# A change to a kernel

A Trainium2 kernel in raw Bass. Each change is traced through the code before it is run; then its result is given, and at the end why.

## The inputs

From the reference program:

~~~python
D_MODEL = 1024
BATCH = 1
SEQ = 512
DEPTH = 2
HEAD_DIM = 64
RET_HEADS = 4
RET_DK = 64
RET_DV = 128
DIL_HEADS = 4
SB_HEADS = 4
MIX_WIDTH = RET_HEADS * RET_DV + DIL_HEADS * HEAD_DIM + SB_HEADS * HEAD_DIM
IN_SIZES = (RET_HEADS * RET_DK, RET_HEADS * RET_DK, RET_HEADS * RET_DV, RET_HEADS * RET_DV,
            DIL_HEADS * HEAD_DIM, DIL_HEADS * HEAD_DIM, DIL_HEADS * HEAD_DIM,
            SB_HEADS * HEAD_DIM, SB_HEADS * HEAD_DIM, SB_HEADS * HEAD_DIM)
IN_WIDTH = sum(IN_SIZES)
D_FF = 2816
BLOCK = 128
RET_CHUNK = 128
WINDOWS = (128, 512, 2048)
DILATIONS = (1, 4, 16)
ROPE_THETA = 10000.0
ALPHA = (2.0 * DEPTH) ** 0.25
BETA = (8.0 * DEPTH) ** -0.25
LN_EPS = 1e-5
GN_EPS = 1e-6
FFN_RES = 0.5
N_MOD = 9
ROT_DIM = HEAD_DIM // 4
ROPE_THETA_2 = 500000.0
A_HEADS = (D_MODEL // 2) // (2 * HEAD_DIM)
B_HEADS = (D_MODEL // 2) // HEAD_DIM
KV_LORA = D_MODEL // 4
IDX_HEADS = 4
IDX_DIM = 64
TOPK_MAX = 256
QBLOCK = 128
C_WIDTH = D_MODEL // 2
CONV_W = 3
def setup_inputs(seed=0):
    out = dict(first_inputs(seed))
    for name, value in second_inputs(seed + 1).items():
        if name != "x":
            out[name + "_2"] = value
    return out
def setup_inputs(seed=0):
    import zlib
    import numpy as np
    out = dict(_drawn_inputs(seed))
    spreads = {}
    factors = {'g_xattn_2': 8.0,
     'g_mem_2': 5.845,
     'gq_x_2': 8.0,
     'gk_x_2': 8.0,
     'lam_q1_2': 6.734,
     'lam_q2_2': 6.533,
     'g_kv_b_2': 5.274,
     'gq_b_2': 8.0,
     'gk_b_2': 8.0,
     'g_kidx_2': 3.614,
     'pool_scale_2': 3.533}
    for name, (base, spread) in spreads.items():
        noise = np.random.default_rng([zlib.crc32(name.encode()), seed]).standard_normal(out[name].shape)
        drawn = base * np.exp(spread * noise) if base else spread * noise
        out[name] = __import__('jax').numpy.asarray(drawn.astype(out[name].dtype))
    for name, factor in factors.items():
        out[name] = (out[name] * factor).astype(out[name].dtype)
    return out
~~~

## The kernel

This version passes the check below. Parts that the changes do not touch are left out, as marked.

~~~python
from contextlib import ExitStack
import numpy as np
import concourse.bass as bass
from concourse import mybir
F32 = mybir.dt.float32
F32R = mybir.dt.float32r
I32 = mybir.dt.int32
ALU = mybir.AluOpType
ACT = mybir.ActivationFunctionType
AXX = mybir.AxisListType.X
P = 128
S = 512
D = 1024
NT = D // P
ALPHA = 4.0 ** 0.25
NEG = -1e30
TAKEN = -3e38
MAGIC = 12582912.0
TWO_PI = 6.283185307179586
C1 = 6.28125
C2 = float(np.float32(TWO_PI - C1))
# ... lines 22 to 27 stand in the diff
    at = 0
    for name, n in (("c", 8), ("b_ada", 144), ("ln_gain", 48), ("ln_bias", 48), ("g_mix", 16),
                    ("g_xattn", 16), ("g_mem", 16), ("g_mlp", 16), ("gq_x", 2), ("gk_x", 2),
                    ("gq_a", 1), ("gk_a", 1), ("gq_b", 1), ("gk_b", 1), ("g_kidx", 1),
                    ("g_sub_a", 1), ("g_kv_b", 2), ("conv_w", 12), ("pool_scale", 4),
                    ("lam", 4)):
        VEC[name] = (at, n)
# ... lines 35 to 37 left out
SEMS = ["pe", "act", "dve", "pool", "st0", "st1", "st2", "cc", "vec", "x", "c1", "c2", "a0", "a1", "a2", "a3", "a4", "a5", "a6", "a7", "misc", "mem", "out"]
def flat(ws):
    for w in ws:
        if w is None:
            continue
        if isinstance(w, list):
# ... lines 44 to 46 left out
class Queue:
# ... lines 48 to 50 left out
    def __call__(self, waits, fn, sig=True, sem=None):
# ... lines 52 to 56 left out
        if sig and sem is None:
            self.n += 1
        if self.eng is not None:
# ... lines 60 to 62 left out
            if sem is not None:
# ... lines 64 to 70 left out
    def done(self, *tokens):
        self.w = list(tokens)
        self.busy = False
class Ring:
    def __init__(self, aps):
        self.slots, self.i = [Slot(a) for a in aps], 0
    def free(self):
        return sum(not s.busy for s in self.slots)
    def get(self, first=None):
        for _ in self.slots:
            i = self.i % len(self.slots)
            s = self.slots[i]
            self.i += 1
            if not s.busy and i < (first or len(self.slots)):
                break
        assert not s.busy
        s.busy = True
        return s
class Prog:
    def __init__(self, nc, dram, out, plan, mem, tag):
        self.nc, self.dram, self.out, self.plan, self.tag = nc, dram, out, plan, tag
# ... lines 92 to 100 left out
        self.HH = mem["HH"]
        self.HL = mem["HL"]
# ... lines 103 to 122 left out
        self.c2 = mem["c2"]
# ... lines 124 to 132 left out
        self.strict = mem["strict"]
# ... lines 134 to 139 left out
        self.order = []
        self.banks = Ring([b[:, :] for b in self.psum[0:6]])
        self.held = Ring([b[:, :] for b in self.psum[6:8]])
        self.tmp = Ring([self.TMP[:, i, :] for i in range(self.TMP.shape[1])])
# ... lines 144 to 147 left out
        self.taken = 0
        self.nload = 0
        self.nsplit = 0
        self.stage_w = {}
        self.landed = {}
# ... lines 153 to 155 left out
        self.base = []
        self.fill = []
        self.hfree = []
        self.ada_acc, self.ada_sum = None, None
        self.every, self.since, self.age = 0, 0, 0
        self.bg, self.active, self.depth, self.spare = [], [], 5, 0
    def alloc(self, ctx, name, shape, dt=F32):
        self.nalloc += 1
        return ctx.enter_context(self.nc.sbuf_tensor(f"{name}_{self.tag}{self.nalloc}", shape, dt))
    def more_tmp(self, ctx, n):
        t = self.alloc(ctx, "xt", [P, n, S])
        new = [Slot(t[:, i, :]) for i in range(n)]
        for x in new:
            x.w = self.base
        self.tmp.slots.extend(new)
        return new
    def less_tmp(self, new):
        assert not any(x.busy for x in new)
        self.tmp.slots = [x for x in self.tmp.slots if x not in new]
    def barrier(self):
        self.base = [(q.key, q.n) for q in (self.pe, self.act, self.dve, self.pool) if q.n]
    def load(self, key, dst, src, waits=()):
        n = self.ndma.get(key, 0) + 1
        self.ndma[key] = n
        self.sp(list(waits), lambda e: e.dma_start(dst, src), sem=key)
        return (key, 16 * n)
    def issue(self, j):
        if j >= len(self.plan):
            return
        name, idx, raw = self.plan[j]
        src = self.dram[name][idx]
        n = src.shape[-1]
# ... lines 188 to 194 stand in the diff
        self.nw += 1
# ... lines 196 to 205 stand in the diff
        self.issue(j + self.NS)
    def take(self, name, idx, raw=False):
        j = self.taken
        self.taken += 1
        self.order.append((name, idx, raw))
        if self.plan is None:
            a = self.WH[:, 0, :]
            if raw:
                return j, self.STAGE[:, 0, :], [], 0
            self.ada_step()
            return j, a, a, [], 0
        assert self.plan[j] == (name, idx, raw)
# ... lines 218 to 224 stand in the diff
                break
            if self.plan[i][2]:
                if i > j:
                    done -= 1
                continue
            if i > j and (i not in self.landed):
                break
            if i >= self.nsplit:
                self.split(i)
                self.nsplit = i + 1
        wh, wl, toks, ws = self.split_of[j]
        self.ada_step()
        return j, wh, wl, toks, ws
    def release(self, ch, token):
        self.age += 1
        if self.age == 2:
            self.ada_flush()
        if self.plan is not None:
            self.wslot[ch[-1]] = [token]
    def release_raw(self, ch, token):
        if self.plan is not None:
            self.stage_w[ch[0]] = [token]
            self.issue(ch[0] + self.NS)
    def mm(self, waits, out, lhsT, rhs, start=True, stop=True, sig=False):
        return self.pe(waits, lambda e: e.matmul(out, lhsT, rhs, start=start, stop=stop,
                                                 skip_group_check=True), sig=sig)
    def mm3(self, waits, out, ah, al, bh, bl, start, stop, sig=False):
        self.mm(waits, out, ah, bh, start, False)
        self.mm([], out, ah, bl, False, False)
        return self.mm([], out, al, bh, False, stop, sig)
    def feat(self, ch, kt, nc_, t, X, xt, N=S, M=P, off=None):
        _, wh, wl, toks, _ = ch
        whv = wh[:, 0:kt * nc_].rearrange("p (k n) -> p k n", k=kt)
        wlv = wl[:, 0:kt * nc_].rearrange("p (k n) -> p k n", k=kt)
        a = t * P if off is None else off
        b = self.banks.get()
        for k in range(kt):
            tok = self.mm3([toks, xt[k], b.w], b.ap[0:M, 0:N], whv[:, k, a:a + M], wlv[:, k, a:a + M],
                           X[0][:, k, 0:N], X[1][:, k, 0:N], k == 0, k == kt - 1, sig=(k == kt - 1))
# ... lines 264 to 270 stand in the diff
            return
        _, wh, wl, toks, _ = ch
        whv = wh[:, 0:kt * 256].rearrange("p (k n) -> p k n", k=kt)
# ... lines 274 to 285 stand in the diff
    def toks(self, ch, kt, nc_, tiles, X, xt, cols=None, n=None, view=None):
        _, wh, wl, toks, _ = ch
        whv = wh[:, 0:kt * nc_].rearrange("p (k n) -> p k n", k=kt)
        wlv = wl[:, 0:kt * nc_].rearrange("p (k n) -> p k n", k=kt)
        c0, n = (0, nc_) if cols is None else cols
        b = self.banks.get()
        for q, i in enumerate(tiles):
            for k in range(kt):
                tok = self.mm3([toks, xt[k], b.w], b.ap[:, q * n:(q + 1) * n],
                               X[0][:, k, i * P:(i + 1) * P], X[1][:, k, i * P:(i + 1) * P],
                               whv[:, k, c0:c0 + n], wlv[:, k, c0:c0 + n],
                               k == 0, k == kt - 1, sig=(k == kt - 1 and i == tiles[-1]))
# ... lines 298 to 300 left out
    def parts(self, hi, lo, src, waits, lo_on=None, free=()):
        th = self.act([waits, list(free)], lambda e: e.activation(hi, src, ACT.Copy))
        q = lo_on or self.pool
        tl = q([waits, th, list(free)], lambda e: e.tensor_tensor(lo, src, hi.bitcast(F32), ALU.subtract))
        return [th, tl]
    def stat(self, b, col, step, src, tok, rhs, start, stop, n=1, tiles=4):
# ... lines 307 to 310 left out
    def rsqrt(self, src, n, eps, waits):
        y = self.yr.get()
        d, v, u, a, g, yy = self.dve, self.NV[:, 0:n], self.NU[:, 0:n], self.NA[:, 0:n], self.NG[:, 0:n], y.ap[:, 0:n]
        t = d([waits, (d.key, d.n)], lambda e: e.tensor_scalar(v, src, eps, None, ALU.add))
# ... lines 315 to 317 left out
        for _ in range(3):
# ... lines 319 to 322 left out
    def spread(self, y, cols, tok, ring=None, tiles=4):
# ... lines 324 to 329 left out
    def ada(self):
# ... lines 331 to 333 left out
        ch = self.take("w_ada", l * 36 + c, raw=True)
# ... lines 335 to 337 left out
        acc = self.ada_acc
        ts, last = self.ada_rows(w, c, acc, ch[2])
# ... lines 340 to 348 left out
    def ada_rows(self, w, c, acc, loaded):
# ... lines 350 to 360 left out
        ts = self.dve(t, lambda e: e.tensor_tensor(a0, a0, a1, ALU.add))
# ... lines 362 to 376 left out
        dst, bias = self.MOD[:, at:at + 2 * n], self.vec("b_ada", at, 2 * n)
# ... lines 378 to 381 left out
    def ada_first(self, n):
        with ExitStack() as ctx:
# ... lines 384 to 393 left out
            for c in (2, 3, 6, 7):
                if c % 2 == 0:
                    acc = self.tmp.get()
# ... lines 397 to 416 left out
    def vec(self, name, i=0, n=1):
        at = VEC[name][0] + i
        return self.VEC[:, at:at + n]
# ... lines 420 to 429 left out
        self.ht = self.to_h(lambda n: [t, tsh, self.x_t[n]], s.ap, sh)
# ... lines 431 to 434 left out
    def to_h(self, before, a, b):
        ht, prev = [], None
        for n in range(NT + 1):
            if n < NT:
                x, hi, q = self.XR[:, n, :], self.HH[:, n, :], self.tmp.get()
                w, an, bn = before(n), a[:, n:n + 1], b[:, n:n + 1]
                t1 = self.dve([w, self.hfree], lambda e: e.tensor_scalar(hi, x, an, bn, ALU.mult, ALU.add))
                t2 = self.act([w, q.w], lambda e: e.activation(q.ap, x, ACT.Identity, bias=bn, scale=an))
# ... lines 443 to 449 left out
            prev = (n, q, [t1, t2])
# ... lines 451 to 456 left out
    def update_gated(self, n, b, tok, s, ts):
        x, c = self.XR[:, n, :], s.ap[:, n:n + 1]
        t = self.dve([tok, ts, self.x_t[n]], lambda e: e.scalar_tensor_tensor(x, b.ap, c, x, ALU.mult, ALU.add))
        b.done(t)
        self.x_t[n] = t
    def update_plain(self, n, b, tok):
# ... lines 463 to 466 left out
    def layer_norm(self, l, idx, mean, nxt):
        gain, beta = self.vec("ln_gain", l * 24 + idx * 8, 8), self.vec("ln_bias", l * 24 + idx * 8, 8)
        s = self.small.get()
        A, B, AG, AB = (s.ap[:, 8 * i:8 * i + 8] for i in range(4))
        if nxt is not None:
# ... lines 472 to 474 left out
            ta = self.dve([t], lambda e: e.tensor_tensor(A, gain, AG, ALU.mult))
            tb = self.dve([t], lambda e: e.tensor_tensor(AB, beta, AG, ALU.mult))
            tb = self.dve([tb, tsh], lambda e: e.tensor_tensor(B, AB, sh, ALU.add))
            t1 = self.dve([ta, tb], lambda e: e.tensor_scalar(AG, gain, ALPHA, None, ALU.mult))
            t2 = self.dve([tb], lambda e: e.tensor_scalar(AB, beta, ALPHA, None, ALU.mult))
            small = [ta, tb, t1, t2]
        acc, ta = mean.w
        b = self.banks.get()
        tb_ = self.mm([ta, b.w], b.ap, self.col1024.to_broadcast([P, P]), acc.ap, sig=True)
        acc.done(tb_)
        rd, sq = [], []
        for n in range(NT):
            x = self.XR[:, n, :]
            td = self.dve([tb_, self.x_t[n]], lambda e: e.tensor_tensor(x, x, b.ap, ALU.subtract))
# ... lines 489 to 492 left out
            q = self.tmp.get()
            ts = self.act([td, q.w], lambda e: e.activation(q.ap, x, ACT.Square))
            rd.append([td, ts])
            sq.append([q, ts])
            if n in (1, 3):
                self.fold(self.pool, sq, n)
        self.fold(self.dve, sq, 7)
        var = self.held.get()
        for i, n in enumerate((1, 3, 7)):
# ... lines 502 to 507 stand in the diff
        y.done(tb_)
        last = []
        def scaled(n):
            x = self.XR[:, n, :]
            t = self.dve([tb_, rd[n]], lambda e: e.tensor_tensor(x, x, b.ap, ALU.mult))
            b.done(t)
            return [t, small] if nxt is not None else t
        if nxt is not None:
            self.ht = self.to_h(scaled, A, B)
        else:
            sq = []
            for n in range(NT):
                x, g, c, q = self.XR[:, n, :], gain[:, n:n + 1], beta[:, n:n + 1], self.tmp.get()
# ... lines 521 to 535 left out
            sums = Slot(None)
            sums.w = sq[7]
            return sums
        if nxt is not None:
            for n in range(NT):
                x, g, c = self.XR[:, n, :], AG[:, n:n + 1], AB[:, n:n + 1]
                self.x_t[n] = self.act([self.ht[n], small], lambda e: e.activation(x, x, ACT.Identity, bias=c, scale=g))
                last.append(self.x_t[n])
        s.done(*last)
    def square_of(self, stats, tiles):
        tv = None
        for n in tiles:
            x, q = self.XR[:, n, :], self.tmp.get()
# ... lines 549 to 552 left out
    def fold(self, eng, sq, n):
        (q, t), (r, u) = sq[n], sq[n - 1]
        sq[n][1] = eng([t, u], lambda e: e.tensor_tensor(q.ap, q.ap, r.ap, ALU.add))
        r.done(sq[n][1])
    def rms_norm(self, name, l, sums=None, meanwhile=None):
        if sums is None:
            sums = Slot(None)
            self.square_of(sums, range(NT))
        acc, ta = sums.w
# ... lines 562 to 567 stand in the diff
            meanwhile[0]()
        b, tb = self.spread(y.ap, range(4), t)
        y.done(tb)
        self.ht = []
        for n in range(NT):
            x, g, q = self.XR[:, n, :], self.vec(name, l * 8 + n), self.tmp.get()
            t = self.dve([tb, q.w, self.x_t[n], self.vec_t], lambda e: e.scalar_tensor_tensor(q.ap, x, g, b.ap, ALU.mult, ALU.mult))
            self.ht.append(self.parts(self.HH[:, n, :], self.HL[:, n, :], q.ap, [t],
                                      self.dve if n % 2 else self.pool, self.hfree))
            q.done(*self.ht[n])
        b.done(t)
        if meanwhile:
            meanwhile[1]()
    def ffn(self, kind, names, l, groups, update, mean):
        H = (self.HH, self.HL)
        self.barrier()
        base = self.base
        sums = Slot(None)
        with ExitStack() as ctx:
            A = [(self.alloc(ctx, "ah", [P, 8, S], F32R), self.alloc(ctx, "al", [P, 8, S], F32R)) for _ in range(2)]
            afree = [base, base]
            up_n = names["n_up"]
            for gi, (g0, G) in enumerate(groups):
                AH, AL = A[gi % 2]
                at = []
                for m in range(G // 2):
                    idx = l * up_n + g0 // 2 + m
                    if kind == "swiglu":
# ... lines 596 to 604 left out
                        for t in range(2):
                            b, tok = self.feat(ch, 8, 256, t, H, self.ht)
                            q, ts = sl[t]
                            ta = self.dve([tok, ts], lambda e, q=q, b=b: e.tensor_tensor(q.ap, q.ap, b.ap, ALU.mult))
# ... lines 609 to 613 left out
                    else:
                        ch = self.take(names["up"], idx)
                        for t, (b, tok) in enumerate(self.feat2(ch, 8, H, self.ht, gi == 0 and m == 0)):
# ... lines 617 to 619 left out
                            ta = self.dve([ts], lambda e, q=q: e.tensor_tensor(q.ap, q.ap, q.ap, ALU.mult))
# ... lines 621 to 642 left out
    def mean_of(self, sums, tiles):
        for n in tiles:
            x = self.XR[:, n, :]
            if n == 0:
                sums.w = [self.tmp.get(6)]
            elif n == 1:
                a = sums.w[0]
                sums.w.append(self.pool([self.x_t[0], self.x_t[1], a.w], lambda e: e.tensor_tensor(
                    a.ap, self.XR[:, 0, :], x, ALU.add)))
            else:
                a, t = sums.w
                q = self.dve if n == NT - 1 else self.pool
                sums.w[1] = q([self.x_t[n], t], lambda e: e.tensor_tensor(a.ap, a.ap, x, ALU.add))
    def square_of(self, sums, tiles):
        for n in tiles:
            x, q = self.XR[:, n, :], self.tmp.get()
            ts = self.act([self.x_t[n], q.w], lambda e: e.activation(q.ap, x, ACT.Square))
            if n == 0:
                sums.w = [q, ts]
            else:
                a, t = sums.w
# ... lines 664 to 676 stand in the diff
            if mean:
                last = c == NT // per - 1
                f = self.mean_of if mean == "ln" else self.square_of
                f(sums, done if last else done[:-2])
                done = done[-2:]
        self.hfree = [tok]
        return sums
    def copy_out(self, dst, b, tok, waits=(), scale=None, q=None, src=None):
        src = b.ap if src is None else src
        q = q or self.act
        if q is self.act:
            if scale is None:
                t = q([tok, list(waits)], lambda e: e.activation(dst, src, ACT.Copy))
            else:
                t = q([tok, list(waits)], lambda e: e.activation(dst, src, ACT.Copy, scale=scale))
        else:
            t = q([tok, list(waits)], lambda e: e.tensor_copy(dst, src))
        return t
    def rope(self, x, tok, perm, cos, sin, ctok=()):
        b = self.banks.get()
        tp = self.mm([tok, b.w, list(ctok)], b.ap, perm, x, sig=True)
        q = self.tmp.get()
        t1 = self.dve([tp, q.w, list(ctok)], lambda e: e.tensor_tensor(q.ap, b.ap, sin, ALU.mult))
        b.done(t1)
        t2 = self.pool([tok, tp, list(ctok)], lambda e: e.tensor_tensor(x, x, cos, ALU.mult))
# ... lines 702 to 704 left out
    def tick(self):
# ... lines 706 to 710 left out
        keep = []
# ... lines 712 to 718 left out
    def pipeline(self, units=()):
        self.bg.extend(units)
        while self.bg or self.active:
            self.tick()
    def softmax_rows(self, src, n, bias, tok, extra=(), mask_from=None):
# ... lines 724 to 737 left out
    def attend(self, Q, K, V, lo, i, n, bias, extra, out, osl, first, last, finish):
        extra = extra()
        b = self.banks.get()
        tok = self.mm([extra, b.w], b.ap[:, 0:n], Q, K, sig=True)
# ... lines 742 to 749 left out
        for j in range(n // P):
            tt = self.pe([t, b.w], lambda e, j=j: e.transpose(b.ap[:, j * P:(j + 1) * P], e_[:, j * P:(j + 1) * P], self.ident),
                         sig=(j == n // P - 1))
# ... lines 753 to 758 left out
        for j in range(n // P):
            to = self.mm([t, o.w, extra], osl(o), V(j), p.ap[:, j * P:(j + 1) * P], j == 0, j == n // P - 1,
                         sig=(j == n // P - 1))
# ... lines 762 to 764 left out
def consts():
# ... lines 766 to 813 left out
    for g, wd in enumerate((2, 4, 8, 16)):
        ct[:, g * 16:(g + 1) * 16] = 1.0 / np.minimum(np.arange(16) + 1, wd)
    c2 = {"sel": sel, "count": ct}
# ... lines 817 to 824 left out
def first_mixer(p, l):
    H = (p.HH, p.HL)
    p.barrier()
    base = p.base
    with ExitStack() as ctx:
        RQ, RK = p.alloc(ctx, "rq", [P, 2, S]), p.alloc(ctx, "rk", [P, 2, S])
        RV, RG = p.alloc(ctx, "rv", [P, 4, S]), p.alloc(ctx, "rg", [P, 4, S])
        DQ, DK, DV = p.alloc(ctx, "dq", [P, 2, S]), p.alloc(ctx, "dk", [P, 2, S]), p.alloc(ctx, "dv", [P, 4, 256])
        SQ, SK, SV = p.alloc(ctx, "sq", [P, 2, S]), p.alloc(ctx, "sk", [P, 2, S]), p.alloc(ctx, "sv", [P, 4, 256])
        NK = p.alloc(ctx, "nk", [P, 2, 1280])
        extra = p.more_tmp(ctx, 3)
        yt = [None] * 8
# ... lines 837 to 839 left out
        def fproj(idx, dst, key, scale=None, eager=False, after=None):
# ... lines 841 to 847 left out
        def tproj(idx, dst, c0, key):
            ch = p.take("w_in", l * 12 + idx)
            for i in (0, 2):
                b, tok = p.toks(ch, 8, 256, [i, i + 1], H, p.ht)
                tk.setdefault(key, []).append(p.copy_out(dst[:, i:i + 2, c0:c0 + 256], b, tok, base,
                                                         src=b.ap.rearrange("p (a n) -> p a n", a=2)))
                b.done(tk[key][-1])
            p.release(ch, tok)
            return tok
        def roped(X, key, kind):
            tk[key] = [p.rope(X[:, t, :], tk[key][t], p.perm1, p.c1(kind + "_cos"), p.c1(kind + "_sin"), [p.c1_t])
                       for t in range(2)]
        def keep(n, o, to, dst, waits=()):
            t = p.copy_out(dst, o, to, waits)
            o.done(t)
            kept[n] = (dst, t)
        offs = [0, 512, 896, 1152]
        nk_t = {}
        nkfree = [[], []]
        sb_last = []
        def sb_unit(h, j, cell):
            r = slice(64 * (h % 2), 64 * (h % 2) + 64)
            n = S - j * P
            nk = NK[:, h % 2, offs[j]:offs[j] + n]
            b = p.banks.get()
            tok = p.mm([tk["sq"], tk["sk"], b.w], b.ap[:, 0:n], SK[r, h // 2, j * P:(j + 1) * P], SQ[r, h // 2, j * P:S], sig=True)
# ... lines 874 to 888 stand in the diff
            for jj in range(j + 1, 4):
                m = S - jj * P
                bt = p.mm([nk_t[h, jj]], b.ap[:, n - m:n], p.one.to_broadcast([P, P]), NK[:, h % 2, offs[jj]:offs[jj] + m],
                          False, jj == 3, sig=(jj == 3))
            if j == 0:
                nkfree[h % 2] = [bt]
            t = p.dve([bt, t2], lambda e: e.tensor_tensor(a, a, b.ap[:, 0:n], ALU.subtract))
# ... lines 896 to 902 stand in the diff
            to = p.mm([t, o.w, tk["sv"]], o.ap[r, j * P:S], SV[:, j, 64 * h:64 * h + 64], a, j == 3, j == 0, sig=True)
            q.done(to)
            if j == 0 and h % 2 == 1:
                keep(6 + h // 2, o, to, SQ[:, h // 2, :])
                sb_last.append(to)
        def sb_units():
            for h in range(4):
# ... lines 910 to 915 left out
        def ret_unit(h, j, cell):
            r = slice(64 * (h % 2), 64 * (h % 2) + 64)
            n = S - j * P
            b = p.banks.get()
            tok = p.mm([tk["rq"], tk["rk"], b.w], b.ap[:, 0:n], RK[r, h // 2, j * P:(j + 1) * P], RQ[r, h // 2, j * P:S], sig=True)
            q = p.tmp.get()
# ... lines 922 to 927 left out
            to = p.mm([t, o.w, tk["rv"]], o.ap[:, j * P:S], RV[:, j, h * P:(h + 1) * P], q.ap[:, 0:n], j == 0, j == 3, sig=True)
# ... lines 929 to 934 left out
        def ret_norm():
# ... lines 936 to 946 left out
            prev = None
            for h in range(5):
                if h < 4:
                    dst, to = oh[h]
# ... lines 951 to 960 left out
                prev = (q, ts)
# ... lines 962 to 966 left out
            for h in range(4):
                dst, to = oh[h]
                b, tb = p.spread(y.ap, [4 * i + h for i in range(4)], t)
                g = RG[:, h, :]
                tg = p.pool([tk["rg"][h], to], lambda e: e.tensor_tensor(g, dst, g, ALU.mult))
                td = p.dve([tb, tg], lambda e: e.tensor_tensor(g, g, b.ap, ALU.mult))
                b.done(td)
                kept[h] = (g, td)
                yield
            y.done(tb)
        def ret_units():
            for h in range(4):
                cell = []
# ... lines 980 to 985 stand in the diff
                def out(cell=cell):
                    if not cell:
                        cell.append(p.held.get())
                    return cell[0]
                for i in range(4):
                    for c in range(2):
                        n = (i + 1) * P
                        r = slice(64 * c, 64 * c + 64)
                        yield p.attend(
                            DQ[r, pr, i * P:(i + 1) * P], DK[r, pr, 0:n],
# ... lines 996 to 1002 stand in the diff
        p.bg.extend(sb_units())
        fproj(0, RQ, "rq")
        fproj(1, RK, "rk")
        roped(RQ, "rq", "ret")
        roped(RK, "rk", "ret")
        tproj(2, RV, 0, "rv")
        tproj(3, RV, 256, "rv")
        p.bg.extend(ret_units())
        tk["rg"] = []
        for c in range(2):
            ch = p.take("w_in", l * 12 + 4 + c)
            for t, (b, tok) in enumerate(p.feat2(ch, 8, H, p.ht)):
                dst = RG[:, 2 * c + t, :]
                tk["rg"].append(p.act([tok, base], lambda e: e.activation(dst, b.ap, ACT.Silu)))
                b.done(tk["rg"][-1])
            p.release(ch, tok)
        fproj(6, DQ, "dq", 0.125)
        fproj(7, DK, "dk")
        roped(DQ, "dq", "dil")
        roped(DK, "dk", "dil")
# ... lines 1023 to 1033 stand in the diff
    return r
def even_mixer(p):
    H = (p.HH, p.HL)
    p.barrier()
    base = p.base
    with ExitStack() as ctx:
        QA, KA, VA = (p.alloc(ctx, n, [P, 4, S]) for n in ("qa", "ka", "va"))
        QB, KB, VB = (p.alloc(ctx, n, [P, 4, S]) for n in ("qb", "kb", "vb"))
        QI, KI = p.alloc(ctx, "qi", [P, 2, S]), p.alloc(ctx, "ki", [P, S])
        BM = p.alloc(ctx, "bm", [P, 1152])
        RT = p.alloc(ctx, "rt", [32, S])
        WI = p.alloc(ctx, "wi", [P, 4, 4])
        ST = p.alloc(ctx, "stt", [P, 4, 16])
        more = p.more_tmp(ctx, 1)
        p.spare, p.depth = 4, 6
        p.dve([p.c2_t, p.rope_t, p.lam_t], lambda e: e.nop(), sig=False)
        raw = {}
        st_t, st_free = [], []
        rt_free = list(base)
# ... lines 1053 to 1072 left out
        def fproj(idx, dst, key, col, stat=True, eager=False):
# ... lines 1074 to 1084 left out
        def group(n, tiles):
# ... lines 1086 to 1097 left out
            prev = None
            for k in range(len(tiles) + 1):
# ... lines 1100 to 1108 left out
                prev = (x, put, t)
# ... lines 1110 to 1115 left out
        ch = p.take("w_kiwi", 0)
        b, tok = p.feat(ch, 8, 132, 0, H, p.ht)
        t_ki = p.copy_out(KI[:, :], b, tok, base)
        squared(b, tok, 0)
        b, tok = p.toks(ch, 8, 132, [0, 1, 2, 3], H, p.ht, cols=(128, 4))
# ... lines 1121 to 1124 left out
        ch = p.take("w_in_e", 7)
        for t, (b, tok) in enumerate(p.feat2(ch, 8, H, p.ht)):
# ... lines 1127 to 1170 left out
        for i, (X, key) in enumerate(((QA, "qa"), (KA, "ka"))):
# ... lines 1172 to 1175 left out
        for c in range(2):
            ch = p.take("w_in_e", 8 + c)
            for i in (0, 2):
                b, tok = p.toks(ch, 8, 256, [i, i + 1], H, p.ht)
                va.append(p.copy_out(VA[:, i:i + 2, 256 * c:256 * c + 256], b, tok, base,
                                     src=b.ap.rearrange("p (a n) -> p a n", a=2)))
# ... lines 1182 to 1191 left out
        def a_unit(h, i, cell):
# ... lines 1193 to 1205 left out
            t1 = p.dve([t1, p.lam_t], lambda e: e.tensor_tensor(s1.ap[:, 4:5], s1.ap[:, 3:4], lam, ALU.mult))
# ... lines 1207 to 1212 left out
            for j in range(i + 1):
                tt = p.pe([t, b.w], lambda e, j=j: e.transpose(b.ap[:, j * P:(j + 1) * P], e0[:, j * P:(j + 1) * P], p.ident),
                          sig=(j == i))
            q0.done(tt)
            pt = p.tmp.get()
# ... lines 1218 to 1223 left out
            for j in range(i + 1):
                to = p.mm([t, o.w, va], o.ap[:, i * P:(i + 1) * P], VA[:, j, h * P:(h + 1) * P], pt.ap[:, j * P:(j + 1) * P],
# ... lines 1226 to 1269 left out
        p.hfree = [last]
# ... lines 1271 to 1274 left out
        ch = p.take("w_kv_up", 0)
# ... lines 1276 to 1291 left out
        order = [(QB, lambda n: raw[("qb", n // 2), n % 2], small.ap[:, 1:2], qb), (KB, lambda n: raw["kb", n], p.vec("gk_b"), kb)]
# ... lines 1293 to 1297 left out
        p.hfree = [tok]
        yt = [None] * 8
        def a_norm():
# ... lines 1301 to 1313 left out
            for h in range(4):
                dst, to = o_raw[h]
# ... lines 1316 to 1322 left out
        def emit(n, o, to):
            yt[n] = p.parts(p.HH[:, n, :], p.HL[:, n, :], o.ap, [to], p.dve, p.hfree)
            o.done(*yt[n])
        def b_units():
            for pr in range(4):
# ... lines 1328 to 1332 left out
                for i in range(4):
                    for c in range(2):
# ... lines 1335 to 1337 left out
                        yield p.attend(
                            QB[r, pr, i * P:(i + 1) * P], KB[r, pr, 0:n],
                            lambda j, pr=pr, c=c: VB[:, j, 64 * (2 * pr + c):64 * (2 * pr + c) + 64],
                            0, i, n, bias, lambda pr=pr, i=i: [qb[pr], kb[pr], vb, bm_t[i]], out,
                            lambda o, r=r, i=i: o.ap[r, i * P:(i + 1) * P], i == 0, i == 3 and c == 1,
                            lambda o, to, pr=pr: emit(4 + pr, o, to))
        p.bg.append(lambda: len(o_raw) == 4)
        p.bg.append(a_norm())
        p.bg.append(lambda: kb[3] and bm_t[3])
        p.pipeline(b_units())
        small.done(*qa, *qb)
        p.less_tmp(more)
        p.spare, p.depth = 0, 5
    return yt
def odd_mixer(p):
    H = (p.HH, p.HL)
    p.barrier()
    base = p.base
    with ExitStack() as ctx:
        GB, GC = p.alloc(ctx, "gb", [P, 4, S]), p.alloc(ctx, "gc", [P, 4, S])
# ... lines 1358 to 1372 stand in the diff
                    b.done(gb[-1])
                elif i < 4:
                    gc.append(p.copy_out(GC[:, n, :], b, tok, base))
                    b.done(gc[-1])
                elif i < 6:
                    u.append(p.dve([tok, gc[n], zt], lambda e, n=n, b=b: e.tensor_tensor(U[:, n, 2:S + 2], GC[:, n, :], b.ap, ALU.mult)))
                    b.done(u[-1])
                else:
# ... lines 1381 to 1425 stand in the diff
    p.barrier()
    base = p.base
    M = 256
    with ExitStack() as ctx:
        MT = p.alloc(ctx, "mt", [P, 8, M])
        MH, ML = p.alloc(ctx, "mh", [P, 8, M], F32R), p.alloc(ctx, "ml", [P, 8, M], F32R)
        QX, KX, VX = p.alloc(ctx, "qx", [P, 4, S]), p.alloc(ctx, "kx", [P, 4, M]), p.alloc(ctx, "vx", [P, 2, S])
        more = p.more_tmp(ctx, 6)
        tl = p.load("mem", MT[:, :, :], p.dram["memT"], base)
        mt = []
        def memory():
            sq = []
            for k in range(8):
                q = p.tmp.get()
# ... lines 1440 to 1442 left out
                else:
                    a, ta = sq
                    sq[1] = p.pool([ts, ta], lambda e: e.tensor_tensor(a.ap[:, 0:M], a.ap[:, 0:M], q.ap[:, 0:M], ALU.add))
# ... lines 1446 to 1483 left out
        def tiles_of(ch, X, xt, dst, n0, n, eager=False):
            raw, sq = [], []
            for t, (b, tok) in enumerate(p.feat2(ch, 8, X, xt, eager, N=n)):
                raw.append(p.copy_out(dst[:, n0 + t, :], b, tok, base, src=b.ap[:, 0:n]))
                q = p.tmp.get()
# ... lines 1489 to 1491 left out
            p.release(ch, tok)
            return raw, sq, tok
        def kproj(c):
            raw, sq, _ = tiles_of(p.take("wkv_x", l * 4 + c), (MH, ML), mt, KX, 2 * c, M)
            p.bg.append(head_norm(KX, M, [2 * c, 2 * c + 1], sq, raw, p.vec("gk_x", l), kx))
        def vproj(c):
            ch = p.take("wkv_x", l * 4 + 2 + c)
            b, tok = p.toks(ch, 8, 256, [0, 1], (MH, ML), mt)
            vx.append(p.copy_out(VX[:, :, 256 * c:256 * c + 256], b, tok, base, src=b.ap.rearrange("p (a n) -> p a n", a=2)))
            b.done(vx[-1])
            p.release(ch, tok)
        sg = p.small.get()
        tg = p.dve([sg.w], lambda e: e.tensor_scalar(sg.ap[:, 0:1], p.vec("gq_x", l), 128.0 ** -0.5, None, ALU.mult))
        def qproj(c):
            raw, sq, tok = tiles_of(p.take("wq_x", l * 2 + c), H, p.ht, QX, 2 * c, S, c == 0)
            p.hfree = [tok]
# ... lines 1508 to 1514 stand in the diff
        qproj(0)
        vproj(1)
        yt, kept = [None] * 4, {}
        def emit(n, o, to):
            kept[n] = p.copy_out(QX[:, n, :], o, to)
            o.done(kept[n])
        def units(heads):
            for h in heads:
# ... lines 1523 to 1527 left out
                for i in range(4):
                    yield p.attend(QX[:, h, i * P:(i + 1) * P], KX[:, h, :],
                                   lambda j, h=h: VX[:, j, h * P:(h + 1) * P], 0, i, M, None, lambda h=h: [qx[h], kx[h], vx], out,
                                   lambda o, i=i: o.ap[:, i * P:(i + 1) * P], i == 0, i == 3,
                                   lambda o, to, h=h: emit(h, o, to))
        p.bg.append(lambda: qx[1] and kx[3])
        p.bg.extend(units((0, 1)))
# ... lines 1535 to 1544 left out
def rope_tables(p):
    ang, n = p.C[:, 2816:3328], p.C[:, 3328:3840]
    base = p.base
    tr = p.load("misc", p.POSI, p.dram["positions"], base)
    for _ in range(24):
# ... lines 1550 to 1584 left out
def whole(p):
# ... lines 1586 to 1596 left out
    for l in range(2):
        gt = {}
        def gated(which):
            def update(n, b, tok):
# ... lines 1601 to 1605 left out
        mean = p.ffn("swiglu", ffn1, l, FFN_GROUPS, gated(2), "ln")
        gt[2][0].done(p.x_t[7])
        p.layer_norm(l, 0, mean, (l, 3, 4))
        mean = first_mixer(p, l)
# ... lines 1610 to 1614 left out
        mean = p.ffn("swiglu", ffn2, l, FFN_GROUPS, gated(8), "ln")
        gt[8][0].done(p.x_t[7])
        sums = p.layer_norm(l, 2, mean, (1, 0, 1) if l == 0 else None)
# ... lines 1618 to 1620 left out
    for l in range(2):
        p.rms_norm("g_mix", l, sums)
        yt = even_mixer(p) if l == 0 else odd_mixer(p)
        sums = cross(p, l, ("w_out_e", "w_out_o")[l], yt)
        p.rms_norm("g_mlp", l, sums)
        sums = p.ffn("relu2", mlp, l, MLP_GROUPS, p.update_plain, "rms" if l == 0 else None)
# ... lines 1627 to 1629 left out
def build(nc, dram, out, tables):
    ctx = ExitStack()
    with ctx:
        def sb(name, shape, dt=F32):
            return ctx.enter_context(nc.sbuf_tensor("s_" + name, shape, dt))
        (cc, ccw), (c1, c1w), (c2, c2w) = tables
# ... lines 1636 to 1638 left out
        mem["HH"], mem["HL"] = sb("hh", [P, NT, S], F32R), sb("hl", [P, NT, S], F32R)
# ... lines 1640 to 1660 left out
        mem["sems"] = {k: ctx.enter_context(nc.semaphore("q_" + k)) for k in SEMS}
# ... lines 1662 to 1672 left out
def kernel(**inputs):
# ... lines 1674 to 1687 left out
    put("w_out", [_tiles(a["w_out"][l], 256) for l in range(2)])
    e = a["w_in_e_2"][0]
    order = [e[:, 0:1024], e[:, 1536:2048], e[:, 2048:2560], e[:, 1024:1536]]
# ... lines 1691 to 1723 left out
    for name, v in arr.items():
        dram[name] = nc.dram_tensor(f"in_{name}", v.shape, _mybir.dt.from_np(v.dtype), kind="ExternalInput").ap()
# ... lines 1726 to 1730 left out
~~~

## The check

Each version is built for the chip and then run in the instruction-level simulator with its race detector on. The run must end, and the outputs must be finite and agree with the reference within bounds. A version can fail by a data race, a semaphore race, a deadlock, NaN or inf, wrong values, a read of memory that it has not written, or a refusal by the build. The simulator fills memory that was never written with NaN and refuses most reads of bytes that still belong to an earlier tile.

## Change 1, to the kernel above

~~~diff
--- before.py
+++ after.py
@@ -22,6 +22,7 @@
 C3 = float(np.float32(TWO_PI - C1 - C2))
 PI_LOW = float(np.nextafter(np.float32(np.pi), np.float32(0)))
 FFN_GROUPS = [(0, 8), (8, 8), (16, 6)]
+ODD_ORDER = (4, 5, 0, 6, 1, 7, 2, 3)
 MLP_GROUPS = [(0, 8), (8, 8), (16, 8), (24, 8)]
 VEC = {}
 def _vec_layout():
@@ -188,7 +189,13 @@
         slot = j % self.NS
         self.landed[j] = self.load(f"st{slot}", self.STAGE[:, slot, 0:n], src,
                                    self.stage_w.get(j - self.NS, []))
-    def split(self, j):
+    def ahead(self):
+        if self.plan is not None:
+            i = self.taken + 1
+            if self.taken < self.nsplit <= i < len(self.plan) and not self.plan[i][2] and i in self.landed:
+                self.split(i, 1.0)
+                self.nsplit = i + 1
+    def split(self, j, share=0.625):
         name, idx, raw = self.plan[j]
         n = self.dram[name][idx].shape[-1]
         slot, ws = j % self.NS, self.nw % self.NW
@@ -196,10 +203,10 @@
         src, wh, wl = self.STAGE[:, slot, 0:n], self.WH[:, ws, 0:n], self.WL[:, ws, 0:n]
         free = self.wslot[ws]
         th = self.act([self.landed[j], free], lambda e: e.activation(wh, src, ACT.Copy))
-        cut = n * 5 // 8
+        cut = int(n * share)
         t1 = self.pool([self.landed[j], th, free], lambda e: e.tensor_tensor(
             wl[:, 0:cut], src[:, 0:cut], wh[:, 0:cut].bitcast(F32), ALU.subtract))
-        t2 = self.dve([self.landed[j], th, free], lambda e: e.tensor_tensor(
+        t2 = t1 if cut == n else self.dve([self.landed[j], th, free], lambda e: e.tensor_tensor(
             wl[:, cut:n], src[:, cut:n], wh[:, cut:n].bitcast(F32), ALU.subtract))
         self.stage_w[j] = [t1, t2]
         self.split_of[j] = (wh, wl, [th, t1, t2], ws)
@@ -218,7 +225,7 @@
         if raw:
             return j, self.STAGE[:, j % self.NS, :], self.landed[j], 0
         done = 0
-        for i in range(max(j, self.nsplit), len(self.plan)):
+        for i in range(j, len(self.plan)):
             if i > j:
                 done += 1
             if done > self.NW - 1 or i >= j + self.NS:
@@ -264,7 +271,7 @@
             if k % 4 == 3:
                 self.tick()
         return b, tok
-    def feat2(self, ch, kt, X, xt, eager=False, N=S):
+    def feat2(self, ch, kt, X, xt, eager=False, N=S, order=None):
         if not eager:
             for t in range(2):
                 yield self.feat(ch, kt, 256, t, X, xt, N)
@@ -274,12 +281,12 @@
         wlv = wl[:, 0:kt * 256].rearrange("p (k n) -> p k n", k=kt)
         bs = [self.banks.get(), self.banks.get()]
         tok = [None, None]
-        for k in range(kt):
+        for i, k in enumerate(order or range(kt)):
             for t in range(2):
                 tok[t] = self.mm3([toks, xt[k], bs[t].w], bs[t].ap[:, 0:N], whv[:, k, t * P:(t + 1) * P],
                                   wlv[:, k, t * P:(t + 1) * P], X[0][:, k, 0:N], X[1][:, k, 0:N],
-                                  k == 0, k == kt - 1, sig=(k == kt - 1))
-            if k % 2 == 1:
+                                  i == 0, i == kt - 1, sig=(i == kt - 1))
+            if i % 2 == 1:
                 self.tick()
         yield bs[0], tok[0]
         yield bs[1], tok[1]
@@ -502,6 +509,7 @@
             q, ts = sq[n]
             tv = self.stat(var, 0, 1, q.ap, ts, self.col1024, i == 0, i == 2)
             q.done(tv)
+        self.ahead()
         y, t, read = self.rsqrt(var.ap[:, 0:4], 4, 1e-5, [tv])
         var.done(read)
         b, tb_ = self.spread(y.ap, range(4), t)
@@ -562,6 +570,8 @@
         st = self.held.get()
         tv = self.stat(st, 0, 1, acc.ap, ta, self.col1024, True, True)
         acc.done(tv)
+        if not meanwhile:
+            self.ahead()
         y, t, read = self.rsqrt(st.ap[:, 0:4], 4, 1e-6, [tv])
         st.done(read)
         if meanwhile:
@@ -664,13 +674,14 @@
                 eng = self.dve if n == NT - 1 else self.pool
                 sums.w[1] = eng([ts, t], lambda e: e.tensor_tensor(a.ap, a.ap, q.ap, ALU.add))
                 q.done(sums.w[1])
-    def project_out(self, name, idx0, kt, nc_, Y, yt, update, mean):
+    def project_out(self, name, idx0, kt, nc_, Y, yt, update, mean, order=None):
         sums, done = Slot(None), []
         per = nc_ // P
         for c in range(NT // per):
             ch = self.take(name, idx0 + c)
-            for t in range(per):
-                b, tok = self.feat(ch, kt, nc_, t, Y, yt)
+            tiles = (self.feat2(ch, kt, Y, yt, True, order=order) if per == 2 and c == 0 else
+                     (self.feat(ch, kt, nc_, t, Y, yt) for t in range(per)))
+            for t, (b, tok) in enumerate(tiles):
                 update(per * c + t, b, tok)
                 done.append(per * c + t)
             self.release(ch, tok)
@@ -874,15 +885,14 @@
             z = b.ap[:, 0:n]
             q = p.tmp.get()
             a = q.ap[:, 0:n]
-            t = p.dve([tok, q.w], lambda e: e.tensor_scalar(a, z, 0.0, -2.0, ALU.max, ALU.mult))
-            t = p.dve([t], lambda e: e.tensor_tensor(a, z, a, ALU.add))
-            t = p.act([t], lambda e: e.activation(a, a, ACT.Exp))
+            t = p.act([tok, q.w], lambda e: e.activation(a, z, ACT.Abs))
+            t = p.act([t], lambda e: e.activation(a, a, ACT.Exp, scale=-1.0))
             t = p.act([t], lambda e: e.activation(a, a, ACT.Ln, bias=1.0))
             yield
             t1 = p.dve([t, base, nkfree[h % 2]], lambda e: e.scalar_tensor_tensor(nk, z, 0.0, a, ALU.max, ALU.add))
             t2 = p.dve([t1], lambda e: e.tensor_tensor(a, z, nk, ALU.subtract))
             b.done(t2)
-            nk_t[h, j] = p.dve([t2], lambda e: e.tensor_tensor(nk[:, 0:P], nk[:, 0:P], p.strict, ALU.mult))
+            nk_t[h, j] = p.pool([t2], lambda e: e.tensor_tensor(nk[:, 0:P], nk[:, 0:P], p.strict, ALU.mult))
             yield
             b = p.banks.get()
             bt = p.mm([nk_t[h, j], b.w], b.ap[:, 0:n], p.later, nk, True, j == 3, sig=(j == 3))
@@ -896,7 +906,7 @@
             b.done(t)
             t = p.act([t], lambda e: e.activation(a, a, ACT.Exp))
             yield
-            t = p.dve([t], lambda e: e.tensor_tensor(a[:, 0:P], a[:, 0:P], p.strict, ALU.mult))
+            t = p.pool([t], lambda e: e.tensor_tensor(a[:, 0:P], a[:, 0:P], p.strict, ALU.mult))
             if not cell:
                 cell.append(p.held.get())
             o = cell[0]
@@ -980,6 +990,9 @@
                 for j in range(4):
                     yield ret_unit(h, j, cell)
             yield ret_norm()
+        def emit(n, o, to):
+            yt[n] = p.parts(p.HH[:, n, :], p.HL[:, n, :], o.ap, [to], p.dve, p.hfree)
+            o.done(*yt[n])
         def dil_units():
             for pr in range(2):
                 cell = []
@@ -996,7 +1009,7 @@
                             lambda j, pr=pr, c=c: DV[:, j, 64 * (2 * pr + c):64 * (2 * pr + c) + 64],
                             0, i, n, p.c1("dil_mask")[:, 384 - i * P:S], lambda: [tk["dq"], tk["dk"], tk["dv"], p.c1_t], out,
                             lambda o, r=r, i=i: o.ap[r, i * P:(i + 1) * P], i == 0, i == 3 and c == 1,
-                            lambda o, to, pr=pr: keep(4 + pr, o, to, DQ[:, pr, :]))
+                            lambda o, to, pr=pr: emit(4 + pr, o, to))
         fproj(9, SQ, "sq", 0.125, eager=True)
         fproj(10, SK, "sk")
         tproj(11, SV, 0, "sv")
@@ -1023,11 +1036,12 @@
         last = tproj(8, DV, 0, "dv")
         p.hfree = [last]
         p.pipeline(dil_units())
-        for i, n in enumerate((6, 7, 0, 1, 2, 3, 4, 5)):
+        order = (6, 7, 0, 1, 2, 3, 4, 5)
+        for i, n in enumerate(order[:6]):
             src, t = kept[n]
             yt[n] = p.parts(p.HH[:, n, :], p.HL[:, n, :], src, [t], (p.pool, p.dve)[i % 2], p.hfree)
         s, ts = p.gate(l, 5, 1.0)
-        r = p.project_out("w_out", l * 4, 8, 256, H, yt, lambda n, b, tok: p.update_gated(n, b, tok, s, ts), "ln")
+        r = p.project_out("w_out", l * 4, 8, 256, H, yt, lambda n, b, tok: p.update_gated(n, b, tok, s, ts), "ln", order)
         s.done(p.x_t[7])
         p.less_tmp(extra)
     p.barrier()
@@ -1358,15 +1372,61 @@
         U = p.alloc(ctx, "u", [P, 4, S + 2])
         Z = p.alloc(ctx, "z", [P, 4, S + 16])
         SA, SB = p.alloc(ctx, "sa", [P, S + 16]), p.alloc(ctx, "sbb", [P, S + 16])
+        PO = p.alloc(ctx, "po", [P, 4, S])
+        PH, PL = p.alloc(ctx, "ph", [P, 512], F32R), p.alloc(ctx, "pl", [P, 512], F32R)
+        WP = p.alloc(ctx, "wp", [P, 2, 512], F32R)
+        more = p.more_tmp(ctx, 2)
         tz = p.pool([base], lambda e: e.memset(U[:, :, 0:2], 0.0))
         tz2 = p.pool([base], lambda e: e.memset(Z[:, :, 0:16], 0.0))
         tz3 = p.pool([base], lambda e: e.memset(SA[:, 0:16], 0.0))
         tz4 = p.pool([base], lambda e: e.memset(SB[:, 0:16], 0.0))
         zt = [tz, tz2, tz3, tz4]
         gb, gc, u, zd = [], [], [], []
-        for i in range(8):
+        out = [None] * 8
+        wp = []
+        def conv(n):
+            acc = GC[:, n, :]
+            w = [p.vec("conv_w", 4 * k + n) for k in range(3)]
+            t = p.dve([u[n]], lambda e: e.tensor_scalar(acc, U[:, n, 0:S], w[0], None, ALU.mult))
+            yield
+            for k in (1, 2):
+                t = p.dve([t], lambda e: e.scalar_tensor_tensor(acc, U[:, n, k:k + S], w[k], acc, ALU.mult, ALU.add))
+            yield
+            t = p.dve([t, gb[n]], lambda e: e.tensor_tensor(acc, acc, GB[:, n, :], ALU.mult))
+            out[n] = (acc, t)
+        def pool():
+            prev, pfree = list(zt), list(base)
+            for g, wd in enumerate((2, 4, 8, 16)):
+                src, t, k = Z[:, g, :], zd[g], 1
+                bufs = [SA[:, :], SB[:, :]]
+                while k < wd:
+                    dst = bufs[0]
+                    t = p.dve([t, prev], lambda e: e.tensor_tensor(
+                        dst[:, 16:S + 16], src[:, 16:S + 16], src[:, 16 - k:S + 16 - k], ALU.add))
+                    src, bufs, k = dst, bufs[::-1], 2 * k
+                    yield
+                q = p.tmp.get()
+                t1 = p.dve([t, q.w], lambda e: e.tensor_scalar(q.ap, src[:, 16:S + 16], 1.0 / wd, None, ALU.mult))
+                t1 = p.dve([t1, p.c2_t], lambda e: e.tensor_tensor(
+                    q.ap[:, 0:16], src[:, 16:32], p.c2("count")[:, g * 16:(g + 1) * 16], ALU.mult))
+                prev = [t1]
+                t1 = p.dve([t1], lambda e: e.tensor_tensor(q.ap, q.ap, Z[:, g, 16:S + 16], ALU.subtract))
+                pt = p.parts(PH[:, :], PL[:, :], q.ap, [t1], p.pool, pfree)
+                q.done(*pt)
+                yield
+                yield
+                b = p.banks.get()
+                tok = p.mm3([wp, pt, b.w], b.ap, WP[:, 0, g * P:(g + 1) * P], WP[:, 1, g * P:(g + 1) * P], PH[:, :],
+                            PL[:, :], True, True, sig=True)
+                pfree = [tok]
+                dst = PO[:, g, :]
+                t = p.act([tok, base], lambda e: e.activation(dst, b.ap, ACT.Identity, scale=p.vec("pool_scale", g)))
+                b.done(t)
+                out[4 + g] = (dst, t)
+                yield
+        for step, i in enumerate((6, 7, 2, 3, 4, 5, 0, 1)):
             ch = p.take("w_in_o", i)
-            for t, (b, tok) in enumerate(p.feat2(ch, 8, H, p.ht, i == 0)):
+            for t, (b, tok) in enumerate(p.feat2(ch, 8, H, p.ht, step == 0)):
                 n = 2 * (i % 2) + t
                 if i < 2:
                     gb.append(p.copy_out(GB[:, n, :], b, tok, base))
@@ -1381,45 +1441,22 @@
                     zd.append(p.copy_out(Z[:, n, 16:S + 16], b, tok, [zt]))
                     b.done(zd[-1])
             p.release(ch, tok)
+            if i == 7:
+                ch = p.take("w_pool", 0)
+                _, wh, wl, toks, _ = ch
+                for k, w in enumerate((wh, wl)):
+                    wp.append(p.act([toks, base], lambda e: e.activation(WP[:, k, :], w[:, 0:512].bitcast(F32), ACT.Copy)))
+                p.release(ch, wp[-1])
+                p.bg.append(pool())
+            if i == 0:
+                p.bg.extend([conv(0), conv(1)])
         p.hfree = [tok]
+        p.pipeline([conv(2), conv(3)])
         yt = [None] * 8
-        for n in range(4):
-            acc = GC[:, n, :]
-            w = [p.vec("conv_w", 4 * k + n) for k in range(3)]
-            t = p.dve([u[n]], lambda e, n=n, w=w, acc=acc: e.tensor_scalar(acc, U[:, n, 0:S], w[0], None, ALU.mult))
-            for k in (1, 2):
-                t = p.dve([t], lambda e, n=n, w=w, acc=acc, k=k: e.scalar_tensor_tensor(acc, U[:, n, k:k + S], w[k], acc, ALU.mult, ALU.add))
-            t = p.dve([t, gb[n]], lambda e, n=n, acc=acc: e.tensor_tensor(acc, acc, GB[:, n, :], ALU.mult))
-            yt[n] = p.parts(p.HH[:, n, :], p.HL[:, n, :], acc, [t], p.pool, p.hfree)
-        ch = p.take("w_pool", 0)
-        pv = []
-        prev = list(zt)
-        for g, wd in enumerate((2, 4, 8, 16)):
-            src, t, k = Z[:, g, :], zd[g], 1
-            bufs = [SA[:, :], SB[:, :]]
-            while k < wd:
-                dst = bufs[0]
-                t = p.dve([t, prev], lambda e, dst=dst, src=src, k=k: e.tensor_tensor(
-                    dst[:, 16:S + 16], src[:, 16:S + 16], src[:, 16 - k:S + 16 - k], ALU.add))
-                src, bufs, k = dst, bufs[::-1], 2 * k
-            q = p.tmp.get()
-            t1 = p.dve([t, q.w], lambda e, q=q, src=src, wd=wd: e.tensor_scalar(q.ap, src[:, 16:S + 16], 1.0 / wd, None, ALU.mult))
-            t1 = p.dve([t1, p.c2_t], lambda e, q=q, src=src, g=g: e.tensor_tensor(
-                q.ap[:, 0:16], src[:, 16:32], p.c2("count")[:, g * 16:(g + 1) * 16], ALU.mult))
-            prev = [t1]
-            t1 = p.dve([t1], lambda e, q=q, g=g: e.tensor_tensor(q.ap, q.ap, Z[:, g, 16:S + 16], ALU.subtract))
-            hi, lo = p.HH[:, 4 + g, :], p.HL[:, 4 + g, :]
-            pt = p.parts(hi, lo, q.ap, [t1], p.dve, p.hfree)
-            q.done(*pt)
-            _, wh, wl, toks, _ = ch
-            b = p.banks.get()
-            tok = p.mm3([toks, pt, b.w], b.ap, wh[:, g * P:(g + 1) * P], wl[:, g * P:(g + 1) * P], hi, lo, True, True, sig=True)
-            q = p.tmp.get()
-            t = p.act([tok, q.w], lambda e, q=q, b=b, g=g: e.activation(q.ap, b.ap, ACT.Identity, scale=p.vec("pool_scale", g)))
-            b.done(t)
-            yt[4 + g] = p.parts(hi, lo, q.ap, [t], p.dve)
-            q.done(*yt[4 + g])
-        p.release(ch, tok)
+        for i, n in enumerate(ODD_ORDER):
+            src, t = out[n]
+            yt[n] = p.parts(p.HH[:, n, :], p.HL[:, n, :], src, [t], (p.pool, p.dve)[i % 2], p.hfree)
+        p.less_tmp(more)
     return yt
 def cross(p, l, name, yt):
     H = (p.HH, p.HL)
@@ -1508,7 +1545,7 @@
             p.bg.append(head_norm(QX, S, [2 * c, 2 * c + 1], sq, [[r, tg] for r in raw], sg.ap[:, 0:1], qx))
         kx, qx, vx = [None] * 4, [None] * 4, []
         p.bg.append(memory())
-        sums = p.project_out(name, 0, 8, 256, H, yt, p.update_plain, "rms")
+        sums = p.project_out(name, 0, 8, 256, H, yt, p.update_plain, "rms", ODD_ORDER if l else None)
         p.until(lambda: len(mt) == 8)
         kproj(0)
         p.rms_norm("g_xattn", l, sums, (lambda: kproj(1), lambda: vproj(0)))
~~~

### Trace

1. Hunks, in order.
- `ODD_ORDER`: a constant, a permutation of 0..7.
- `ahead`/`split(share)`: an early split of chunk `taken+1` into WH/WL, with Pool doing all of the low half.
- `take`: loop starts at `j` instead of `max(j, nsplit)`.
- `feat2(order)`: contraction order, start/stop by position.
- `layer_norm`, `rms_norm`: call `ahead` before `rsqrt`.
- `project_out`: first chunk through eager `feat2`, two banks at once.
- `sb_unit`: Abs and Exp(-x) on ACT; two `strict` products move to Pool.
- `first_mixer`: dilated results go from the held bank straight into HH/HL rows 4, 5; `order` passed on.
- `odd_mixer`: new PO, PH, PL, WP and two temporaries; conv and pool become generators; input order 6,7,2,3,4,5,0,1.
- `cross`: passes `ODD_ORDER` for l=1.

2. `ahead`. Its condition `self.taken < self.nsplit <= i` with `i = taken+1` means nsplit == taken+1. Since nsplit is only set to i+1 after a non-raw split, plan[taken] is split and non-raw, and no raw chunk lies between it and i. NW is left out; take NW=2. Suppose chunk 9 was last taken, 10 is split, taken=10, nsplit=11: `ahead` splits 11 into the slot of the non-raw chunk before 10. Could that slot still be read? `free = self.wslot[ws]` is the token set by `release`, and both call sites come after `project_out` or `ffn`, whose loops end in `self.release(ch, tok)`. In `cross`, `rms_norm("g_xattn")` has `meanwhile`, so `ahead` is skipped there. The slot is released. With NW=3, a steady nsplit of taken+2 makes `ahead` do nothing.

3. `take` afterwards: j=10, nsplit=12. i=10 gives done=0, already split; i=11 done=1, already split; i=12 done=2 > NW-1, break. Under the old start, i=12 would have counted as done=1 and overwritten the slot of chunk 10, so the new start is what makes `ahead` safe. In the ordinary case j=10, nsplit=11: i=11 done=1 is split, as before. Raw entries still undo their count. Closed.

4. `split` at share 1.0: `cut = n`, Pool covers wl[0:n], and `t2 = t1`, so no empty DVE operand is built. STAGE is reread by a load only after `stage_w[j] = [t1, t2]`; t1 waited on th, so the ACT read is covered. At 0.625, `int(n * share)` equals n*5//8 exactly (1056 gives 660). `landed[i]` was checked. Every awaited token belongs to an instruction issued earlier, so no cycle arises.

5. `feat2` with order (6,7,0,1,2,3,4,5): i=0, k=6 has start True; i=3, k=1 has neither flag; i=7, k=5 has stop and the signal. Should start follow k? With k==0 it would restart in the middle; the code uses `i == 0`. Each tile has its own bank, so one group's start cannot clear the other's bits: the Trainium skill's PSUM page limits the zero region to one bank. The waits `xt[k]` follow the same index.

6. `project_out`: `per == 2 and c == 0` fits the fixed 256 in `feat2`. Tiles yield (b, tok) and `update` frees each bank. The final tok is tile 1's last matmul; TensorE completes matmuls in program order by the skill's page, so release and hfree cover tile 0. Two of six banks are held during ticks; only `memory()` can be in the background in `cross`, and nothing remains after `pipeline` in `first_mixer`. Four ticks occur in either form. The generator expression is consumed before `ch` changes.

7. `sb_unit`. ACT reads z in PSUM after `tok`, writes |z| to a, then exp(-|z|), then ln(1+.). The removed DVE pair formed z - 2max(z,0) = -|z|, so the value is the same. The t1 that follows waits on the final Ln. Abs is listed by the skill as filler in every activation set.
Pool mask: `nk[:, 0:P]` and `p.strict` are SBUF, legal for Pool. The write waits t2, which waited t1, so nk is complete. PE waits `nk_t`. The next writer of nk waits nkfree, a PE token after those reads.
Does Pool see `strict` written? Its load stands in omitted lines. The old DVE product waited only t2, so whatever ordered it lies before it on the DVE queue or in t2's chain. The new wait on t2's completion inherits that; the second Pool product inherits it through `[bt, t2]`, then ACT Exp. PE then waits the Pool token, which follows the Exp that wrote a's remaining columns.

8. Dilated `emit`: HH/HL rows 4 and 5 are overwritten during `p.pipeline(dil_units())`. Might a projection still read them? `last = tproj(8, ...)`, then `p.hfree = [last]`, precede the pipeline, and `emit` reads `p.hfree` when called. The remaining units read RQ, SQ, DQ and the like, not HH. ACT reads the held bank, then DVE after `th`: not both at once. `o.done(*yt[n])` holds the bank for both. DVE has only one PSUM input. yt[4], yt[5] come from `emit`; `order[:6]` fills 6,7,0,1,2,3. All eight are set.

9. Space in `odd_mixer`: 8+8 for GB, GC, about 8.2+8.4 for U, Z, 4.2 for SA, SB, plus 8+2+2+4+4 new: about 57 KiB. `even_mixer` has 48 in six tensors, plus QI 4, KI 2, BM 4.5, RT 2, temporary 2: about 63; the FFN's A pairs alone take 64. The growth fits under scopes that already build.

10. `odd_mixer` order. i=6,7 fill zd[0..3] before `pool()` is queued. i=2,3 fill gc[0..3] before i=4,5 use `gc[n]`. u is complete before i=0 appends gb[0], gb[1]; only then conv(0), conv(1); conv(2), conv(3) follow i=1. No index is early. conv overwrites GC after `u[n]`, GC's only other reader. U's leading columns are memset under zt, awaited by u.

11. `w_pool`: ACT copies wh and wl under `toks` and base into WP, both F32R. Releasing on `wp[-1]` suffices because ScalarE is strict FIFO and that token counts the later copy. Matmul waits `[wp, pt, b.w]`. For g=0, PH/PL wait base; for g=1..3, `pfree = [tok]`, the matmul that read them. PO is written under base.
SA/SB: g=0 waits zt; wd=2 writes SA only; at g=1 `prev = [t1]` from the count product, later on DVE than the scaling read, guards SA. For wd=16 the buffers go SA, SB, SA, SB, and src and dst always differ.
q is freed by `q.done(*pt)` before yielding, so `less_tmp(more)` finds nothing of `pool()` busy.

12. Could HH be overwritten early now? `pool()` uses PH/PL, so HH is written only by the final `parts`, under hfree = i=1's last matmul; `pool()`'s tok is local and cannot replace it. `pipeline` has drained all generators, so out[0..7] are set. `cross` then takes `p.barrier()` before reusing the memory. Lambdas over loop variables run within the call when an engine exists, as the nearby undefaulted ones rely on.

13. No fault was found. The riskiest access is the early WH/WL write by `ahead`, closed by `free = self.wslot[ws]` together with `for i in range(j, len(self.plan))`. What remains uncertain is NW and the body of `tick`, both left out. The forecast is a pass.

Verdict before the run: it passes the check (chance of passing: 88 in 100).

### Result

The version passed the check.

## Why change 1 passed

A near version failed with a data race:

~~~text
RaceCondition: Single-core race (core 0)
WRITE(s_wh) without proper synchronization with prior op READ(s_wh) which is PE instruction #7503, but this WRITE is only synchronized with PE instructions through #7501.
Prior Instruction I-14717 :  PE Matmult out=[dt.float32@ps0_set:[[512, 128], [1, 512]]] in=[dt.float32r@s_hl_set:[[4096, 128], [1, 512]], dt.float32r@s_wh_set:[[4096, 128], [1, 128]]] start_tensor_calc=False stop_tensor_calc=False tile_size=(128, 128) tile_position=(0, 0) 
[cut]
~~~

From that version to this one:

~~~diff
--- before.py
+++ after.py
@@ -226,5 +226,5 @@
             return j, self.STAGE[:, j % self.NS, :], self.landed[j], 0
         done = 0
-        for i in range(max(j, self.nsplit), len(self.plan)):
+        for i in range(j, len(self.plan)):
             if i > j:
                 done += 1
~~~

The easiest place to break is the ring of split weight slots. `ahead` splits one chunk early, leaving `nsplit` two past the chunk that `take` hands out next.

Take two slots, j=10 and `nsplit`=12. With `for i in range(j, len(self.plan))`, chunk 10 counts 0 and chunk 11 counts 1; chunk 12 counts 2, exceeds `self.NW - 1` and stops the loop. With the old `max(j, self.nsplit)`, the loop starts at 12, counts it as 1 and splits it into chunk 10's slot before chunk 10's matmuls are issued. `free = self.wslot[ws]` then holds only the slot's previous release, so the copy into `wh` has no wait on those matmuls.

The near version's message fits: a WRITE to `s_wh` races a READ by PE #7503 and is ordered only through #7501. The matmul takes `s_hl` and `s_wh`, the second product of `mm3`. Only the loop start differs between the versions. The message does not name the writing instruction; the ACT copy in `split` is likely. Two slots are also likely: the printed row of `s_wh` is 4096 elements, and a chunk of 8 × 256 takes 2048. The rule comes from the code: a slot may be refilled only after its current chunk is released.

On a chip. No chip run of this version is shown, and a pass in the simulator leaves that open.

The trace in hindsight. The forecast was right. Step 3 decided it: it names the slot overwritten under the old start, and the near version's race on `s_wh` bears it out. 

Step 13's doubt about `NW` is answered only as likely: the 4096-element row of `s_wh` suggests two slots. The body of `tick` stays unprinted, and the pass shows only that no fault arose from it in this run. Step 7 rested on an omitted load of `strict`, and step 2 on the unprinted end of `cross`, for the release before `rms_norm("g_mlp", l, sums)`.

To carry over. When a change lets a prefetch run further ahead, recount the loop that bounds it: entries already prefetched must still count against the slots, or a refill lands in the slot about to be read, with a wait only on its previous use.
